# A change to a kernel

A Trainium2 kernel in raw Bass. Each change is traced through the code before it is run; then its result is given, and at the end why.

## The inputs

From the reference program:

~~~python
D_MODEL = 1024
BATCH = 1
SEQ = 1024
DEPTH = 1
DEC_BATCH = 8
DEC_SEQ = 4
PAST_LEN = 8192
PAGE_SIZE = 128
H_A = 4
HD_A = 128
D_A = H_A * HD_A
CONV_W = 4
GDN_CHUNK = 64
H_B = 4
DH_B = 64
D_B = H_B * DH_B
SGU_CHUNK = 128
H_C = 4
N_C = 64
D_C = H_C * N_C
RANK_W = 64
RANK_A = 64
RANK_G = 128
D_MIX = D_A + D_B + D_C
AB_SPLITS = (D_A, D_A, D_A, D_A, H_A, H_A, D_B, D_B)
C_SPLITS = (D_C, D_C, D_C, RANK_W, RANK_A, RANK_G)
C_OFF = sum(AB_SPLITS)
N_C_IN = sum(C_SPLITS)
N_IN = C_OFF + N_C_IN
N_GROUPS = 4
EXPERTS_PER_GROUP = 4
N_EXPERTS = N_GROUPS * EXPERTS_PER_GROUP
TOP_K_IN_GROUP = 2
D_FF_E = 512
NORM_EPS = 1e-6
LN_EPS = 1e-5
GN_EPS = 64e-5
kernel_name = "hymba_style_gdn_sgu_rwkv7_hmoe_step"
~~~

The reference program's inputs, by name, type and shape:

~~~text
x_prompt: float32 [1, 1024, 1024]
x_sample: float32 [8, 4, 1024]
state_gdn: float32 [1, 8, 4, 128, 128]
state_gdn_conv: float32 [1, 8, 3, 1536]
state_rwkv: float32 [1, 8, 4, 64, 64]
state_rwkv_shift: float32 [1, 8, 1024]
norm_mix: float32 [1, 1024]
norm_ffn: float32 [1, 1024]
norm_final: float32 [1024]
w_in: float32 [1, 1024, 3592]
gdn_conv_w: float32 [1, 4, 1536]
gdn_a_log: float32 [1, 4]
gdn_dt_bias: float32 [1, 4]
gdn_norm_w: float32 [1, 128]
sgu_ln_w: float32 [1, 256]
sgu_ln_b: float32 [1, 256]
sgu_w: float32 [1, 4, 128, 128]
sgu_b: float32 [1, 4, 128]
rwkv_mu: float32 [1, 1024]
rwkv_w0: float32 [1, 256]
rwkv_w_up: float32 [1, 64, 256]
rwkv_a0: float32 [1, 256]
rwkv_a_up: float32 [1, 64, 256]
rwkv_g_up: float32 [1, 128, 256]
rwkv_k_k: float32 [1, 256]
rwkv_k_a: float32 [1, 256]
rwkv_r_k: float32 [1, 4, 64]
rwkv_ln_w: float32 [1, 256]
rwkv_ln_b: float32 [1, 256]
w_out: float32 [1, 1024, 1024]
router_group_w: float32 [1, 1024, 4]
router_group_b: float32 [1, 4]
router_expert_w: float32 [1, 1024, 16]
router_expert_b: float32 [1, 16]
expert_w_gate: float32 [1, 16, 1024, 512]
expert_w_up: float32 [1, 16, 1024, 512]
expert_w_down: float32 [1, 16, 512, 1024]
~~~

## The kernel

This version passes the check below. Parts that the changes do not touch are left out, as marked.

~~~python
from contextlib import ExitStack
import math
import numpy as np
import concourse.bass as bass
from concourse import mybir
ds = bass.ds
F32 = mybir.dt.float32
U32 = mybir.dt.uint32
I32 = mybir.dt.int32
ALU = mybir.AluOpType
ACT = mybir.ActivationFunctionType
AX_X = mybir.AxisListType.X
P = 128
D = 1024
KD = D // P
SEQ = 1024
NT = SEQ // P
NB, TB = 8, 4
NS = NB * TB
NTOK = SEQ + NS
NEXT = NTOK + NB
TILES = NT + 1
# ... lines 23 to 38 left out
               ("rwkv_k_k", 2), ("rwkv_k_a", 2), ("rwkv_r_k", 2), ("rwkv_ln_w", 2), ("rwkv_ln_b", 2),
               ("gdn_norm_w", 1)):
    ROWS[_n] = (_at, _r)
    _at += _r
NROWS = _at
SEMS = """masks zeroed rows setupT cs sw small samp_w
x0 x1 rstd hn xT hT shift_out
# ... lines 46 to 55 stand in the diff
    return t * P
class Names(dict):
    __getattr__ = dict.__getitem__
class Ctx:
    def __init__(self, nc, stack):
        self.nc, self.stack = nc, stack
    def sb(self, name, *shape, dt=F32):
        return self.stack.enter_context(self.nc.sbuf_tensor(name, list(shape), dt))
def bc(ap, axis, n):
    u = ap.unsqueeze(axis)
    shape = list(u.shape)
    shape[axis] = n
    return u.to_broadcast(shape)
def make_masks(pool, m, s):
# ... lines 70 to 75 left out
    def sel(view, pattern, base, chm, op=ALU.is_ge, fill=0.0):
        g.affine_select(out=view, in_=view, compare_op=op, fill=fill, base=base, pattern=pattern,
# ... lines 78 to 117 left out
def build(nc, A, O, debug=None):
    with ExitStack() as root:
        root.enter_context(nc.allow_non_contiguous_dma(reason="small transposed parameters and state rows"))
        def sems(prefix, names):
            return Names(**{n: root.enter_context(nc.semaphore(prefix + n)) for n in names})
        s = sems("s_", SEMS)
        ps = root.enter_context(nc.psum_tensor("ps", [P, 8, 512], F32))
# ... lines 125 to 141 left out
        Q = Ctx(nc, persist)
# ... lines 143 to 151 left out
        pre = [Q.sb(f"pre_{u}", P, 3 + SEQ + NB * (3 + TB)) for u in range(2)]
# ... lines 153 to 161 left out
        T = Ctx(nc, p1)
        lora = T.sb("lora_up", P, DC)
        gup = T.sb("g_up", P, DC)
        hT = T.sb("hT", P, KD, NEXT)
# ... lines 166 to 169 left out
        with nc.Block() as block:
# ... lines 171 to 216 left out
            def _(pe):
# ... lines 218 to 227 left out
                def token_tile(i, u, n):
                    T_ = 2 * i + u
                    pe.wait_ge(s.hn, T_ + 3)
                    pe.wait_ge(s.hT, T_ + 1)
# ... lines 232 to 234 left out
                    last.then_inc(s.xT, 1)
# ... lines 236 to 244 left out
            def _(act):
                for n, (r0, r) in ROWS.items():
# ... lines 247 to 253 left out
                    act.dma_start(rowtab[r0:r0 + r, :], src).then_inc(s.rows, 16)
# ... lines 255 to 271 left out
            def _(dve):
                dve.sem_inc(s.hn, 2)
                dve.sem_inc(s.hT, 2)
                dve.sem_inc(s.xT, 2)
# ... lines 276 to 283 left out
                def norm(i, u, n, col):
                    T_ = 2 * i + u
                    dve.wait_ge(s.rstd, T_ + 1)
                    dve.wait_ge(s.xT, T_ + 1)
                    dve.tensor_scalar(hn[u][0:n, :], x[u][0:n, :], ssq[u][0:n, 0:1], None, ALU.mult).then_inc(s.hn, 1)
                    dve.wait_ge(s.xT, T_ + 3)
                    dve.tensor_tensor(hT[:, :, col], ps[:, 2 * u:2 * u + 2, :].rearrange("p a (k n) -> p (a k) n", n=P)[:, :, 0:n],
                                      bc(vec("norm_mix", 0, KD), 2, n), ALU.mult).then_inc(s.hT, 1)
# ... lines 292 to 300 left out
        acc = [acc2[:, u, :] for u in range(2)]
# ... lines 302 to 317 left out
        with nc.Block() as block:
# ... lines 319 to 334 left out
            def _(pool):
# ... lines 336 to 341 left out
                pool.dma_start(O["gdn_conv_sample"].rearrange("o b j c -> (o b j) c"), tails_rows[3:27, :]).then_inc(s.out_c, 16)
# ... lines 343 to 345 left out
            def _(pe):
                pe.sem_inc(s.pj, 2)
# ... lines 348 to 410 left out
            def _(act):
                act.sem_inc(s.pj_evac, 2)
                act.sem_inc(s.nrm_ln, 2)
# ... lines 414 to 423 left out
                with act.Fori(0, NPQ // 2) as i:
                    for u in range(2):
                        evac_conv(u, i)
                    for u in range(2):
                        act.wait_ge(s.conv, 2 * i + u + 3)
                        act.activation(qkv[:, ds(2 * i + u, 1), :], acc[u], ACT.Silu).then_inc(s.silu, 1)
# ... lines 430 to 460 left out
                act.sem_inc(s.pj_evac, 1)
# ... lines 462 to 502 left out
            def _(dve):
                dve.sem_inc(s.conv, 2)
                dve.sem_inc(s.mixd, 2)
                dve.sem_inc(s.nrm_done, 1)
# ... lines 507 to 509 left out
                dve.sem_inc(s.zeroed, 1)
                def conv(u, i):
# ... lines 512 to 515 left out
                    dve.wait_ge(s.silu, n + 1)
# ... lines 517 to 528 left out
                dve.sem_inc(s.silu, 2)
# ... lines 530 to 533 left out
                dve.sem_inc(s.tails, 1)
# ... lines 535 to 562 left out
                for c in range(2):
                    dve.tensor_tensor(cb[:, 2 + c, :], cb[:, 2 + c, :], acc[c], ALU.mult).then_inc(s.g_e, 1)
# ... lines 565 to 597 left out
        gc_rows = nc.dram_tensor("log_decay_rows", [NT * H, P], F32, kind="Internal").ap()
        gc_sample = nc.dram_tensor("sample_log_decay_rows", [H, NS], F32, kind="Internal").ap()
        spatial_gating(nc, O, sems("g_", SGU_SEMS), ps, m, ub, vbn, sguT, sgb, lnwb, gcum, gc_rows, gc_sample)
# ... lines 601 to 603 left out
        early = sems("pre_", "zz z s w".split())
        prompt_sems = Names(**{n: nc.alloc_semaphore(name="tp_" + n) for n in PROMPT_SEMS})
        prompt_stage(nc, A, O, prompt_sems, early, ps, m, g, gc_rows)
        nc.clear_and_free_semaphores(list(prompt_sems.values()))
        nc.all_engine_barrier()
        F = Ctx(nc, root)
        xy = F.sb("residual", P, TILES, D)
# ... lines 611 to 619 stand in the diff
            debug(nc, locals())
def spatial_gating(nc, O, sem, ps, m, ub, vbn, sguT, sgb, lnwb, gcum, gc_rows, gc_sample):
    with ExitStack() as st:
        T = Ctx(nc, st)
        vc = [T.sb(f"v_centred_{u}", P, 4, H, HC) for u in range(2)]
        sqv = [T.sb(f"v_squares_{u}", P, 4, H, HC) for u in range(2)]
        st4 = [T.sb(f"v_stats_{u}", P, 2, 4, H) for u in range(2)]
# ... lines 627 to 630 left out
        with nc.Block() as block:
            @block.tensor
            def _(pe):
                def transposes(i):
                    t0, k, n = batches[i]
                    b = 4 * (i % 2)
                    if i == 2:
                        pe.wait_ge(sem.vn, 1)
# ... lines 639 to 643 left out
                def mix(i):
                    t0, k, n = batches[i]
                    b = 4 * (i % 2) + 2
                    pe.wait_ge(sem.vn, i + 1)
# ... lines 648 to 676 left out
            def _(dve):
# ... lines 678 to 697 left out
                def scale(i):
# ... lines 699 to 709 left out
                    dve.tensor_tensor(c2, c2, bc(lnwb[0:n, 1, :], 1, k), ALU.add).then_inc(sem.vn, 1)
# ... lines 711 to 737 left out
            def _(sp):
                sp.wait_ge(sem.gcs, 1)
                sp.dma_start(gc_rows, gcr[:]).then_inc(sem.gco, 16)
                sp.dma_start(gc_sample, gcs[:]).then_inc(sem.gco, 16)
                sp.wait_ge(sem.vn, 3)
                sp.dma_start(O["chunk_v_sample"][0].rearrange("b t c -> (b t) c"),
                             vc[0][0:NS, 0].rearrange("p h d -> p (h d)")).then_inc(sem.rows_out, 16)
                sp.wait_ge(sem.rows_out, 16)
# ... lines 746 to 750 left out
def prompt_stage(nc, A, O, s, early, ps, m, g, gc_rows):
    with ExitStack() as st:
        B = Ctx(nc, st)
        sb = lambda name, *shape: B.sb("p_" + name, *shape)
# ... lines 755 to 762 left out
        S, XA, vnew = sb("S", P, H, P), sb("XA", P, H, P), sb("vnew", P, H, P)
# ... lines 764 to 793 left out
        with nc.Block() as block:
            @block.gpsimd
            def _(pool):
                def decays(e):
                    pool.wait_ge(s.scan, e + 1)
# ... lines 799 to 803 left out
                    pool.tensor_tensor(ax[:], ac[:], g.lw[:, :, cols(e)], ALU.subtract).then_inc(s.aex, 1)
                def keys(e):
                    pool.wait_ge(s.e123, e + 1)
# ... lines 807 to 810 left out
                    if e >= 2:
                        pool.wait_ge(s.y1, e - 1)
                    for j in range(2):
                        pool.tensor_tensor(KR[e % 2][:, j, 0, :], g.kk[j][:, cols(e)], ax[:, j, :], ALU.mult)
                    pool.tensor_tensor(KR[e % 2][:, :, 1, :], g.cb[:, 0:2, cols(e)], ac[:], ALU.mult).then_inc(s.krk, 1)
                def differences(e):
# ... lines 817 to 821 left out
                    last.then_inc(s.dtp, 1)
                def masked(e):
                    pool.wait_ge(s.dexp, e + 1)
# ... lines 825 to 828 left out
                pool.sem_inc(s.init, 1)
# ... lines 830 to 833 left out
                for t in range(-1, NT):
                    u, e = t + 1, t + 2
                    if t == NT - 1:
                        pool.memset(g.lw[:, :, 0:SEQ], 0.0).then_inc(early.zz, 1)
# ... lines 838 to 842 left out
                    if u < NT:
# ... lines 844 to 855 left out
                        pool.tensor_tensor(gq[u % 2][:], g.qkv[:, 0:4, cols(u)], gq[u % 2][:], ALU.mult).then_inc(s.kqd, 1)
# ... lines 857 to 1082 left out
            def _(act):
                def exps(e):
                    act.wait_ge(s.aex, e + 1)
# ... lines 1086 to 1093 left out
                    last.then_inc(s.e123, 1)
# ... lines 1095 to 1098 left out
                def decay_exps(e):
                    act.wait_ge(s.dtp, e + 1)
                    act.activation(at[e % 2][:], at[e % 2][:], ACT.Exp)
                    act.activation(gq[e % 2][:], gq[e % 2][:], ACT.Exp).then_inc(s.dexp, 1)
                exps(0)
                decay_exps(0)
                for t in range(-1, NT):
# ... lines 1106 to 1108 left out
                    if state:
                        act.wait_ge(s.xq, now)
                        act.activation(flat(XC[:]), ps[:, 5, 0:256], ACT.Copy).then_inc(s.xc, 1)
# ... lines 1112 to 1116 left out
                    if state:
                        act.wait_ge(s.pp, now)
                        act.activation(flat(PC[:]), ps[:, 5, 256:512], ACT.Copy, scale=-1.0).then_inc(s.pc, 1)
                    if prep:
                        act.wait_ge(s.tokT, nxt)
                        if state:
                            act.wait_ge(s.y1, now)
                        act.activation(tokKB[:].rearrange("p a b n -> p (a b n)"), ps[:, 0, :], ACT.Copy)
                        act.activation(flat(tokV[:]), ps[:, 1, 0:256], ACT.Copy).then_inc(s.tokc, 1)
# ... lines 1126 to 1138 left out
                    if prep:
                        act.wait_ge(s.trv, nxt)
                        if state:
                            act.wait_ge(s.X, now)
# ... lines 1143 to 1180 left out
            def _(dve):
                def scan(e):
                    if e >= 1:
                        dve.wait_ge(s.krk, e)
                    for j in range(2):
                        last = dve.tensor_tensor_scan(ac[:, j, :], m.ones[:], g.lw[:, j, cols(e)], 0.0, ALU.mult, ALU.add)
                    last.then_inc(s.scan, 1)
# ... lines 1188 to 1200 left out
                for t in range(-1, NT):
# ... lines 1202 to 1204 left out
                    if state:
# ... lines 1206 to 1209 left out
                        dve.tensor_tensor(XA[:], vtok[:], bank(4), ALU.subtract).then_inc(s.X, 1)
                        dve.wait_ge(s.vn, now)
                        dve.tensor_tensor(vnew[:], bank(4), bc(g.beta_all[:, t, :], 2, P), ALU.mult).then_inc(s.vnew, 1)
                        dve.wait_ge(s.zp, now)
                        dve.wait_ge(s.y1, now)
# ... lines 1215 to 1273 left out
            def _(sp):
# ... lines 1275 to 1279 left out
                sp.wait_ge(early.zz, 1)
                for h in range(H):
                    r = slice(64 * (h % 2), 64 * (h % 2) + 64)
                    for q in range(2):
                        sp.dma_start(z_in[r, q, :, h // 2, r], A["state_rwkv"][0, 4 * q:4 * q + 4, h].rearrange("b v k -> v b k")).then_inc(early.z, 16)
                sp.wait_ge(s.trv, NT)
                sp.wait_ge(s.trk, NT)
                sp.wait_ge(s.kqd, NT)
                sp.dma_start(g.qkv[:, 0:KD, 0:D], A["w_out"][0].rearrange("(k p) d -> p k d", p=P)).then_inc(early.w, 16)
                for h in range(H):
                    sp.dma_start(S_in[h], A["state_gdn"][0, :, h].rearrange("b k v -> k b v")).then_inc(early.s, 16)
                sp.wait_ge(s.Sup, NT)
                sp.dma_start(O["gdn_prompt"][0, 0].rearrange("h k v -> k h v"), S[:]).then_inc(s.out, 16)
                sp.wait_ge(s.fin, 1)
                for x in range(2):
# ... lines 1295 to 1308 stand in the diff
    tokm = g.bb[:, 1, 0:SEQ].rearrange("p (x b v) -> p x b v", x=2, b=NB)
    h2T = [g.kk[u][:, 0:D].rearrange("p (k n) -> p k n", k=KD) for u in range(2)]
    h2 = [g.cb[:, u, 0:D] for u in range(2)]
    mix = [g.zg[:, k, :] for k in range(4)] + [g.ub[:, k, :] for k in range(2)] + [g.cb[:, 6 + k, :] for k in range(2)]
    sm = slice(SEQ, NTOK)
    order = list(range(NT - 1)) + [NT, NT - 1]
# ... lines 1315 to 1317 left out
    W = NG + NE
    with ExitStack() as st:
        T = Ctx(nc, st)
        ssq = [T.sb(f"ffn_ssq_{u}", P, 2) for u in range(2)]
        wr = T.sb("w_router", P, KD, NG + NE)
        rb = T.sb("router_bias", P, NG + NE)
        L = T.sb("logits", P, TILES, NG + NE)
# ... lines 1325 to 1331 left out
        sel = T.sb("choice_onehot", P, 2, TILES, NE)
        sel2 = T.sb("choice_product", P, 2, TILES, NE)
        sels = T.sb("chosen", P, TILES, NE)
        rank = T.sb("rank", P, TILES, NE)
        ntile, incl, first = (T.sb(k, P, NE) for k in ("r_nslots", "r_incl", "r_first_slot"))
        rk, fk, sk, fl = (T.sb(k, P, 2, TILES) for k in ("r_rank", "r_choice_first", "r_slot", "r_slots_before"))
        ids = T.sb("quarter_rows", P, TILES)
# ... lines 1339 to 1344 stand in the diff
        mk = T.sb("s_masks", P, 171)
        RW, LEV0, EYE, SEQM, FM = mk[:, 0:64], mk[:, 64:96], mk[:, 96:128], mk[:, 128:136], mk[:, 136:168]
        BETA, GC, KDF = mk[:, 168:169], mk[:, 169:170], mk[:, 170:171]
        wide = lambda a: g.cb[:, 3, a * P:a * P + P]
        kdec, Xs, vnew, on, sj = (wide(a) for a in range(5))
        gch, eg, egn = (wide(a).rearrange("p (h n) -> p h n", h=H) for a in range(5, 8))
# ... lines 1351 to 1365 left out
        def x_tile(i):
            return xy[0:NS, NT, :] if order[i] == NT else xy[:, order[i], :]
        with nc.Block() as block:
            @block.sync
            def _(sp):
                sp.dma_start(gch, gc_sample.partition_broadcast(P)).then_inc(s.gql, 16)
                for h in range(H):
                    sp.dma_start(gct[q[h], :], gc_sample[h, :].partition_broadcast(NS)).then_inc(s.gql, 16)
                sp.dma_start(xy[:, 0:2, :], A["x_prompt"][0, 0:2 * P].rearrange("(t p) d -> p t d", p=P)).then_inc(s.x0, 16)
                sp.dma_start(wr[:, :, 0:NG], A["router_group_w"][0].rearrange("(k p) c -> p k c", p=P)).then_inc(s.wr, 16)
                sp.dma_start(wr[:, :, NG:NG + NE], A["router_expert_w"][0].rearrange("(k p) c -> p k c", p=P)).then_inc(s.wr, 16)
                sp.dma_start(rb[:, 0:NG], A["router_group_b"][0].partition_broadcast(P)).then_inc(s.wr, 16)
                sp.dma_start(rb[:, NG:NG + NE], A["router_expert_b"][0].partition_broadcast(P)).then_inc(s.wr, 16)
                sp.dma_start(xy[:, 2:NT, :], A["x_prompt"][0, 2 * P:SEQ].rearrange("(t p) d -> p t d", p=P)).then_inc(s.x1, 16)
                sp.dma_start(xy[0:NS, NT, :], A["x_sample"].rearrange("b t d -> (b t) d")).then_inc(s.x1, 16)
# ... lines 1381 to 1388 stand in the diff
                out_rows(6)
                out_rows(7)
                sp.wait_ge(s.zof, 1)
                for h in range(H):
                    for a in range(2):
                        sp.dma_start(O["rwkv_sample"][0, 4 * a:4 * a + 4, h].rearrange("b v k -> v b k"), zin[r[h], a, :, h // 2, r[h]]).then_inc(s.st_out, 16)
                out_rows(LAST)
                wgu, wd = expert_weight_buffers(g)
                sp.wait_ge(s.out, 2 * TILES)
                load_gate_up(sp, A, wgu[0], 0, moe_sems.g0)
                sp.wait_ge(s.st_out, 16 * 3 * H)
                load_down(sp, A, wd[0], 0, moe_sems.d0)
                sp.wait_ge(s.h2p, TILES)
                sp.wait_ge(s.h2o0, 16 * ((TILES + 1) // 2))
# ... lines 1403 to 1413 stand in the diff
                pool.memset(qbm[:], 0.0)
                pool.wait_ge(s.e123, 1)
                pool.tensor_tensor(KB[:, :, 0, :], g.cb[:, 2:4, sm], e2[:], ALU.mult)
                pool.tensor_tensor(KB[:, :, 1, :], g.bb[:, :, sm], e2[:], ALU.mult).then_inc(s.krb, 1)
                for j in range(2):
                    pool.tensor_tensor(KR[:, j, 0, :], g.kk[j][:, sm], ax[:, j, :], ALU.mult)
# ... lines 1420 to 1424 left out
                last.then_inc(s.krk, 1)
                pool.wait_ge(s.eg, 1)
                pool.tensor_tensor(windows(kbm[:]), by_seq(g.qkv[:, 4:8, sm]), by_seq(egn), ALU.mult)
                pool.tensor_tensor(windows(qbm[:]), by_seq(g.qkv[:, 0:4, sm]), by_seq(eg), ALU.mult).then_inc(s.kqd, 1)
                pool.wait_ge(s.tokc, 1)
                pool.tensor_tensor(tokm[:, 0], bc(tok[:, 2, :], 1, NB), bc(SEQM, 2, HC), ALU.mult)
                pool.wait_ge(s.pc, 1)
                pool.tensor_tensor(tokm[:, 1], bc(PC, 1, NB), bc(SEQM, 2, HC), ALU.mult).then_inc(s.tokm, 1)
                pool.wait_ge(s.vnew, 1)
                pool.tensor_tensor(vm, bc(vnew, 1, NB), bc(SEQM, 2, P), ALU.mult).then_inc(s.vm, 1)
# ... lines 1435 to 1444 left out
            def _(pe):
# ... lines 1446 to 1452 left out
                def transposes(i):
                    n, u = rows(i), i % 2
                    pe.wait_ge(s.h2, i + 1)
                    if i >= 1:
                        pe.wait_ge(s.hT, i)
# ... lines 1458 to 1461 left out
                def router(i):
                    n, u = rows(i), i % 2
                    pe.wait_ge(s.hT, i + 1)
# ... lines 1465 to 1469 left out
                def state_in():
                    pe.wait_ge(pre.z, 16 * 2 * H)
# ... lines 1472 to 1475 left out
                    last.then_inc(s.zt, 1)
                def masks_by_head():
                    pe.wait_ge(s.i4, 1)
                    pe.wait_ge(s.zc, 1)
# ... lines 1480 to 1488 left out
                    last.then_inc(s.mk, 1)
                def grams_a():
                    pe.wait_ge(s.zc, 2)
# ... lines 1492 to 1496 left out
                    last.then_inc(s.gA, 1)
                def grams_c():
                    pe.wait_ge(s.krk, 1)
                    pe.wait_ge(s.zc, 4)
# ... lines 1501 to 1507 left out
                    last.then_inc(s.gC, 1)
# ... lines 1509 to 1513 left out
                def flip():
                    pe.wait_ge(s.tt1, 1)
                    by_block(lambda x, h: TT1[q[h], x, :], lambda x, h: m.ident[q[h], q[h]], 0).then_inc(s.fl, 1)
                def level_y():
                    pe.wait_ge(s.t1, 1)
                    by_block(lambda x, h: LT[q[h], x, :], lambda x, h: T1[q[h], x, :], 64).then_inc(s.yl, 1)
                def level_t():
                    pe.wait_ge(s.ym, 1)
                    by_block(lambda x, h: Ym[q[h], x, :], lambda x, h: TT1[q[h], x, :], 128).then_inc(s.wl, 1)
                def residuals():
                    pe.wait_ge(s.kqd, 1)
                    pe.wait_ge(pre.s, 16 * H)
# ... lines 1526 to 1530 left out
                    last.then_inc(s.X, 1)
                    pe.wait_ge(s.tokc, 1)
# ... lines 1533 to 1537 left out
                    last.then_inc(s.xq, 1)
                def solves():
                    pe.wait_ge(s.tt2, 1)
                    pe.wait_ge(s.Xc, 1)
                    for h in range(H):
                        last = pe.matmul(ps[q[h], 7, P:2 * P], TT2[q[h], 0, :], Xs[q[h], :], start=True, stop=True)
                    last.then_inc(s.vn, 1)
                    pe.wait_ge(s.xc, 1)
                    for h in range(H):
                        last = pe.matmul(ps[q[h], 6, HC:2 * HC], TT2[q[h], 1, :], XC[q[h], :], start=True, stop=True)
                    last.then_inc(s.pp, 1)
                def outputs():
                    pe.wait_ge(s.vnew, 1)
# ... lines 1551 to 1556 left out
                    pe.wait_ge(s.pc, 1)
                    pe.wait_ge(s.kdc, 1)
# ... lines 1559 to 1598 left out
                pe.wait_ge(pre.w, 16)
# ... lines 1600 to 1652 left out
                pe.matmul(ps[:, 5, TILES * NE:2 * TILES * NE], m.ones[:], cols, start=True, stop=True).then_inc(s.rl, 1)
# ... lines 1654 to 1659 left out
            def _(act):
# ... lines 1661 to 1673 left out
                def to_channels(i):
# ... lines 1675 to 1680 left out
                    last.then_inc(s.hT, 1)
                act.wait_ge(s.zt, 1)
                for a in range(4):
                    act.activation(g.cb[:, 4 + a // 2, (a % 2) * 512:(a % 2) * 512 + 512], ps[:, 4 + a, :], ACT.Copy).then_inc(s.zc, 1)
                act.wait_ge(s.aex, 1)
# ... lines 1686 to 1688 left out
                act.activation(ax[:], ax[:], ACT.Exp, scale=DECAY).then_inc(s.e123, 1)
                act.wait_ge(s.gql, 16 * (H + 1))
                act.activation(eg, gch, ACT.Exp)
                act.drain()
                act.activation(egn, eg, ACT.Copy, scale=-1.0).then_inc(s.eg, 1)
                act.wait_ge(s.dtp, 1)
                act.activation(at, at, ACT.Exp).then_inc(s.dexp, 1)
                act.wait_ge(s.gAd, 1)
                act.activation(kdec, ps[:, 5, 128:256], ACT.Copy, scale=KDF).then_inc(s.kdc, 1)
                act.wait_ge(s.gCd, 1)
                act.activation(tok.rearrange("p x k -> p (x k)"), ps[:, 6, 128:320], ACT.Copy).then_inc(s.tokc, 1)
                norm(0)
                act.wait_ge(s.fl, 1)
                act.activation(T1.rearrange("p x n -> p (x n)"), ps[:, 4, 0:64], ACT.Copy).then_inc(s.t1, 1)
# ... lines 1703 to 1706 left out
                act.wait_ge(s.X, 1)
                act.activation(Xs, ps[:, 7, 0:P], ACT.Copy).then_inc(s.Xc, 1)
                act.wait_ge(s.xq, 1)
                act.activation(XC, ps[:, 6, 0:HC], ACT.Copy).then_inc(s.xc, 1)
                act.wait_ge(s.pp, 1)
                act.activation(PC, ps[:, 6, HC:2 * HC], ACT.Copy, scale=-1.0).then_inc(s.pc, 1)
# ... lines 1713 to 1750 left out
            def _(dve):
# ... lines 1752 to 1762 left out
                last.then_inc(s.scan, 1)
# ... lines 1764 to 1790 left out
                dve.wait_ge(s.mk, 1)
                dve.tensor_copy(mk[:], ps[:, 4, 0:171]).then_inc(s.mkc, 1)
                dve.drain()
                dve.wait_ge(s.gql, 16 * (H + 1))
                dve.tensor_scalar(at, gct, GC, 0.0, ALU.subtract, ALU.min).then_inc(s.dtp, 1)
                dve.wait_ge(s.dexp, 1)
                dve.tensor_tensor(at, at, RW[:, NS:2 * NS], ALU.mult)
                dve.drain()
                dve.wait_ge(s.gA, 1)
                dve.scalar_tensor_tensor(LT[:, 0, :], ps[:, 5, 32:64], BETA, at, ALU.mult, ALU.mult)
                dve.tensor_tensor(atq, ps[:, 5, 0:32], at, ALU.mult).then_inc(s.gAd, 1)
                residual(0, 1)
                dve.wait_ge(s.gC, 1)
                dve.tensor_tensor(MR.rearrange("p a n -> p (a n)"), ps[:, 6, 0:64], RW, ALU.mult)
                dve.tensor_copy(LT[:, 1, :], ps[:, 6, 64:96])
                dve.tensor_tensor(LB, ps[:, 6, 96:128], RW[:, NS:2 * NS], ALU.mult).then_inc(s.gCd, 1)
# ... lines 1807 to 1809 left out
                dve.tensor_tensor(TT1, bc(EYE, 1, 2), tl, ALU.subtract).then_inc(s.tt1, 1)
# ... lines 1811 to 1814 left out
                dve.wait_ge(s.yl, 1)
                dve.tensor_tensor(Ym, ps[:, 4, 64:128].rearrange("p (x n) -> p x n", x=2), bc(FM, 1, 2), ALU.mult).then_inc(s.ym, 1)
# ... lines 1817 to 1819 left out
                dve.wait_ge(s.wl, 1)
                dve.tensor_tensor(TT2, TT1, ps[:, 4, 128:192].rearrange("p (x n) -> p x n", x=2), ALU.subtract).then_inc(s.tt2, 1)
# ... lines 1822 to 1824 left out
                dve.wait_ge(s.vn, 1)
                dve.tensor_scalar(vnew, ps[:, 7, P:2 * P], BETA, None, ALU.mult).then_inc(s.vnew, 1)
# ... lines 1827 to 1874 left out
                def step(f, *a):
                    r = f(*a)
                    dve.drain()
                    return r
# ... lines 1879 to 1895 left out
                step(dve.tensor_tensor, w2[:], w2[:], w1[:], ALU.subtract)
                dve.sem_inc(s.rt, 1)
                dve.wait_ge(s.ex, 2)
                step(dve.tensor_reduce, den[:], ex[:], AX_X, ALU.add)
                step(dve.tensor_scalar, w1[:], w2[:], 1.0, None, ALU.add)
                step(dve.tensor_tensor, den[:], den[:], w1[:], ALU.mult)
                step(dve.reciprocal, w1[:], den[:])
                step(dve.tensor_tensor, w2[:], w2[:], w1[:], ALU.mult)
                for c, w in enumerate((w1, w2)):
                    dve.tensor_copy(route.w[:, c, :], w[:].rearrange("p t o -> p (t o)"))
                step(dve.tensor_scalar, oh[:, NT, :], oh[:, NT, :], valid[:], None, ALU.mult)
# ... lines 1907 to 1911 left out
                before = ps[:, 5, 0:TILES * NE].rearrange("p (t e) -> p t e", e=NE)
                total = ps[:, 5, TILES * NE:2 * TILES * NE].rearrange("p (t e) -> p t e", e=NE)
                by_expert = lambda a: a.rearrange("p t e -> p e t")
                step(dve.tensor_copy, tote[:], by_expert(total))
                step(dve.tensor_tensor_scan, cume[:].rearrange("p e t -> p (e t)"), restart[:].rearrange("p e t -> p (e t)"),
                     tote[:].rearrange("p e t -> p (e t)"), 0.0, ALU.mult, ALU.add)
                dve.tensor_scalar(ntile[:], cume[:, :, TILES - 1], 1.0 / ROWS_SLOT, -(ROWS_SLOT + 1.0) / (2 * ROWS_SLOT), ALU.mult, ALU.add)
# ... lines 1919 to 1925 stand in the diff
                step(dve.tensor_reduce, rk[:], sel2[:], AX_X, ALU.add)
                dve.tensor_scalar(fl[:], rk[:], 1.0 / ROWS_SLOT, -(ROWS_SLOT - 1.0) / (2 * ROWS_SLOT), ALU.mult, ALU.add)
                step(dve.tensor_tensor, sel2[:].rearrange("p c t e -> p (c t) e"), sel[:].rearrange("p c t e -> p (c t) e"),
                     bc(first[:], 1, 2 * TILES), ALU.mult)
                dve.tensor_scalar(fl[:], fl[:], ROUND, None, ALU.add)
                step(dve.tensor_reduce, fk[:], sel2[:], AX_X, ALU.add)
                step(dve.tensor_scalar, fl[:], fl[:], -ROUND, None, ALU.add)
                dve.tensor_tensor(sk[:], fl[:], fk[:], ALU.add)
                step(dve.scalar_tensor_tensor, fl[:], fl[:], -float(ROWS_SLOT), rk[:], ALU.mult, ALU.add)
                pairs = lambda a: a[:].rearrange("p c t -> p (c t)")
                dve.tensor_tensor(Bcol, bc(iota[:, 0:TABLE], 1, 2 * TILES), bc(pairs(sk), 2, TABLE), ALU.is_equal)
                step(dve.tensor_tensor, Arow, bc(iota[:, 0:ROWS_SLOT], 1, 2 * TILES), bc(pairs(fl), 2, ROWS_SLOT), ALU.is_equal)
                by_choice = Arow.rearrange("p (c t) n -> p c t n", c=2)
                for c in range(2):
                    last = dve.tensor_tensor(by_choice[:, c], by_choice[:, c], bc(ids[:], 2, ROWS_SLOT), ALU.mult)
                last.then_inc(s.rt, 1)
                dve.scalar_tensor_tensor(rk[:], fk[:], float(ROWS_SLOT), rk[:], ALU.mult, ALU.add)
# ... lines 1943 to 1949 stand in the diff
                dve.wait_ge(s.rl, 2)
                dve.tensor_scalar(route.token[:], ps[:, 6, 0:TABLE], quad[:], None, ALU.add)
def expert_weight_buffers(g):
    flat, cbf, zgf = (b[:].rearrange("p a n -> p (a n)") for b in (g.qkv, g.cb, g.zg))
    wgu = [b[:, 0:2 * KD * FF].rearrange("p (x k f) -> p x k f", x=2, k=KD) for b in (flat, cbf)]
    wd = [b.rearrange("p (k d) -> p k d", d=D) for b in (flat[:, 2 * KD * FF:2 * KD * FF + FF * KD], zgf[:, 0:FF * KD])]
    return wgu, wd
def load_gate_up(sp, A, buf, e, sem):
    for x, name in enumerate(("expert_w_gate", "expert_w_up")):
        sp.dma_start(buf[:, x], A[name][0, ds(e, 1)].rearrange("o (k p) f -> p (o k) f", p=P)).then_inc(sem, 16)
def load_down(sp, A, buf, e, sem):
    sp.dma_start(buf, A["expert_w_down"][0, ds(e, 1)].rearrange("o (k p) d -> p (o k) d", p=P)).then_inc(sem, 16)
def experts(nc, A, s, ps, m, g, route, h2_rows, y_rows):
    with ExitStack() as st:
        T = Ctx(nc, st)
        QD, QF = D // 4, FF // 4
# ... lines 1966 to 1977 stand in the diff
        with nc.Block() as block:
# ... lines 1979 to 1985 stand in the diff
                    for u in range(2):
                        q = bound(sp, 2 * i + u - 1)
                        sp.wait_ge(s.gu, q)
# ... lines 1989 to 2031 stand in the diff
                def gate_up(q, u):
                    pe.wait_ge(s.xT, q + 1)
                    for k in range(KD):
                        for c in range(4):
                            last = pe.matmul(gu_bank[c4[c], 0:2 * QF].rearrange("p (x f) -> p x f", x=2), xT[:, k % 2, k // 2, :],
                                             wgu[u][:, :, k, c * QF:c * QF + QF], start=(k == 0), stop=(k == KD - 1))
                    last.then_inc(s.gu, 1)
                def down_before(q, u, loads):
                    pe.wait_ge(in_d[u], 16 * loads)
                    pe.wait_ge(s.hT, q)
                    pe.wait_ge(s.acc, q)
                    for k in range(4):
                        for c in range(4):
                            last = pe.matmul(y_bank[c4[c], 0:QD], heT[:, c4[k]], wd[u][:, k, c * QD:c * QD + QD], start=(k == 0), stop=(k == 3))
                    last.then_inc(s.down, 1)
                def hidden(q):
                    pe.wait_ge(s.he, q + 1)
                    pe.transpose(hT_bank[:, 0:QF], he[:], m.ident[:]).then_inc(s.hTp, 1)
                def expert(i, u, first=False):
# ... lines 2051 to 2093 stand in the diff
                nf = g.vec("norm_ffn", 0, KD).rearrange("p (c s) -> p s c", s=2)
                def channels(q):
                    dve.wait_ge(s.xTp, q + 2)
                    dve.tensor_tensor(xT[:], xT_bank[:, 0:2 * P].rearrange("p (s c t) -> p s c t", s=2, c=4), bc(nf, 3, ROWS_SLOT),
# ... lines 2098 to 2106 stand in the diff
    with ExitStack() as st:
        T = Ctx(nc, st)
        flat = g.qkv[:].rearrange("p a n -> p (a n)")
        wrow, junk = flat[:, 0:D], flat[:, D:2 * D]
        rows = [[flat[:, (2 + 2 * b + c) * D:(3 + 2 * b + c) * D] for c in range(2)] for b in range(3)]
        got = (s.c0, s.c1, s.c2)
        ssq = T.sb("final_ssq", P, TILES, 2)
        with nc.Block() as block:
            @block.gpsimd
            def _(pool):
                for t in range(TILES):
                    n = P if t < NT else NS
                    if t >= 3:
                        pool.wait_ge(s.used, t - 2)
                    for c in range(2):
                        pool.indirect_dma_start(rows[t % 3][c][0:n], None, y_rows,
                                                bass.IndirectOffsetOnAxis(ap=route.slot[0:n, c, t:t + 1], axis=0)).then_inc(got[t % 3], 16)
            @block.sync
            def _(sp):
                sp.dma_start(wrow, A["norm_final"].partition_broadcast(P)).then_inc(s.w, 16)
                for t in range(TILES):
                    sp.wait_ge(s.y, t + 1)
                    dst = O["y_prompt"][0, t * P:t * P + P, :] if t < NT else O["y_sample"].rearrange("b t d -> (b t) d")
                    sp.dma_start(dst, xy[0:(P if t < NT else NS), t, :]).then_inc(s.out, 16)
                sp.wait_ge(s.out, 16 * TILES)
            @block.scalar
            def _(act):
                act.preload_act_table_set(LNEXP)
                for t in range(TILES):
                    n = P if t < NT else NS
                    act.drain()
                    act.wait_ge(s.used, t + 1)
# ... lines 2139 to 2144 left out
            def _(dve):
                def add(t):
# ... lines 2147 to 2152 left out
                    last.then_inc(s.used, 1)
                dve.wait_ge(s.w, 16)
                add(0)
                for t in range(TILES):
# ... lines 2157 to 2160 left out
                    dve.scalar_tensor_tensor(xy[0:n, t, :], xy[0:n, t, :], ssq[0:n, t, 0:1], wrow[0:n], ALU.mult, ALU.mult).then_inc(s.y, 1)
# ... lines 2162 to 2193 left out
~~~

## The check

Each version is built for the chip and then run in the instruction-level simulator with its race detector on. The run must end, and the outputs must be finite and agree with the reference within bounds. A version can fail by a data race, a semaphore race, a deadlock, NaN or inf, wrong values, a read of memory that it has not written, or a refusal by the build. The simulator fills memory that was never written with NaN and refuses most reads of bytes that still belong to an earlier tile. The race detector takes semaphore waits and drains, with what follows from them, as order. Queue order serves between TensorE's matmuls and transposes, except in the row-tile case below; on another engine it does not order a compute instruction's write after an earlier compute instruction's read, whatever the distance. It also counts as data races, when nothing orders them, two engines on one PSUM bank and 32-partition quadrant, reads included; two matmuls from different row tiles of one tiling mode into one bank and quadrant; and two Pool instructions in which different Q7 cores both read or both write the same 16 partitions, the cores being counted from each operand's start partition. A wait on an engine's compute instruction covers its earlier compute instructions. Most reads of SBUF or PSUM bytes last written under another tensor's name are refused, padding included.

## Change 1, to the kernel above

~~~diff
--- before.py
+++ after.py
@@ -46,10 +46,11 @@
 w0 w1 pj pj_evac conv silu mixd sq nrm nrm_ln rs nrm_done gt_sb gt_T gt_ready
 gb g_e tails tails_sb out_c drv""".split()
 SGU_SEMS = "vT var rstd vn mix vout rows_out gcT gcs gco".split()
-MOE_SEMS = "g0 g1 d0 d1 r0 r1 r2 r3 xg xTp xT gu silu he hTp hT down acc yout zero fill filled".split()
+MOE_SEMS = "g0 g1 d0 d1 r0 r1 r2 r3 ix xg xTp xT gu silu he hTp hT down acc y0 y1 y2 y3".split()
 FIN_SEMS = "w c0 c1 c2 used rstd y out".split()
-ROWS_SLOT, SLOTS, RING = 32, 82, 4
-TABLE = SLOTS + RING + 2
+ROWS_SLOT, SLOTS, RING = 32, 96, 4
+ROUNDS = (SLOTS + 1) // RING + 1
+TABLE = ROUNDS * RING + RING
 ROUND = 1.5 * 2.0 ** 23
 NE, NG, EPG, FF = 16, 4, 4, 512
 def tokens(t):
@@ -611,9 +612,9 @@
         route = Names(w=F.sb("choice_weights", P, 2, TILES), slot=F.sb("choice_slots", P, 2, TILES, dt=U32),
                       token=F.sb("slot_rows", P, TABLE, dt=U32), first=F.sb("first_slot", P, NE + 3, dt=U32))
         h2_rows = nc.dram_tensor("h2_rows", [NTOK, D], F32, kind="Internal").ap()
-        y_rows = nc.dram_tensor("expert_rows", [(SLOTS + 1) * ROWS_SLOT, D], F32, kind="Internal").ap()
+        y_rows = nc.dram_tensor("expert_rows", [ROUNDS * RING * ROWS_SLOT, D], F32, kind="Internal").ap()
         moe_sems = sems("e_", MOE_SEMS)
-        output_stage(nc, A, O, sems("o_", TAIL_SEMS), early, moe_sems, ps, m, g, xy, route, h2_rows, gc_sample)
+        output_stage(nc, A, O, sems("o_", TAIL_SEMS), early, moe_sems, ps, m, g, xy, route, h2_rows, y_rows, gc_sample)
         experts(nc, A, moe_sems, ps, m, g, route, h2_rows, y_rows)
         combine(nc, A, O, sems("f_", FIN_SEMS), g, xy, route, y_rows)
         if debug:
@@ -1295,14 +1296,14 @@
                     r = slice(64 * x, 64 * x + 64)
                     sp.dma_start(O["rwkv_prompt"][0, 0].rearrange("(c x) v k -> x v c k", x=2)[x], Zp[r, :, r]).then_inc(s.out, 16)
                 sp.wait_ge(s.out, 16 * 3)
-TAIL_SEMS = """i4 gql mk mkc zt zc scan aex e123 krb krk eg kqd dtp dexp gA gAd kdc gC gCd tokc tt1 fl t1 yl ym wl tt2 X xq Xc xc vn pp vnew pc
+TAIL_SEMS = """zeros zf i4 gql mk mkc zt zc scan aex e123 krb krk eg kqd dtp dexp gA gAd kdc gC gCd tokc tt1 fl t1 yl ym wl tt2 X xq Xc xc vn pp vnew pc
 o y on ysc yn oT bon yT sout tokm vm sc dS Sup dz zadd zdec zo zof st_out w x0 x1 wr wrn out x2 h2 h2p hT h2o0 h2o1 lg lgd rl rt ex""".split()
 def sample_views(g):
     S = [g.qkv[:, 8 + h, 0:SEQ].rearrange("p (b v) -> p b v", b=NB) for h in range(H)]
     zin = g.lw[:, :, 0:SEQ].rearrange("p q (b c k) -> p q b c k", b=4, c=2)
     Z = g.cb[:, 4:6, 0:SEQ].rearrange("p q (b c k) -> p q b c k", b=4, c=2)
     return S, zin, Z
-def output_stage(nc, A, O, s, pre, moe_sems, ps, m, g, xy, route, h2_rows, gc_sample):
+def output_stage(nc, A, O, s, pre, moe_sems, ps, m, g, xy, route, h2_rows, y_rows, gc_sample):
     wo = g.qkv[:, 0:KD, 0:D]
     S, zin, Z = sample_views(g)
     vm = g.bb[:, 0, 0:SEQ].rearrange("p (b v) -> p b v", b=NB)
@@ -1339,6 +1340,7 @@
         quad, back = T.sb("column_group", P, 1), T.sb("rows_behind", P, 1)
         tote, cume, restart = (T.sb(k, P, NE, TILES) for k in ("r_tile_counts", "r_count_before", "r_restart"))
         fours = T.sb("r_fours", P, 1)
+        zeros = T.sb("zero_rows", P, D)
         Arow = g.ub[:].rearrange("p a n -> p (a n)")[:, 0:2 * TILES * ROWS_SLOT].rearrange("p (a n) -> p a n", n=ROWS_SLOT)
         Bcol = g.bb[:].rearrange("p a n -> p (a n)")[:, 0:2 * TILES * TABLE].rearrange("p (a n) -> p a n", n=TABLE)
         i4, l4 = T.sb("ident_by_head", NS, H, NS), T.sb("lev1_by_head", NS, H, NS)
@@ -1381,8 +1383,12 @@
                 def out_rows(i):
                     sp.wait_ge(s.h2, i + 1)
                     sp.dma_start(h2_rows[where(i), :], h2[i % 2][0:rows(i), :]).then_inc((s.h2o0, s.h2o1)[i % 2], 16)
+                blank = y_rows.rearrange("(z p a) d -> z p a d", z=5, p=P)
                 for i in range(6):
                     out_rows(i)
+                    if i < 5:
+                        sp.wait_ge(s.zeros, 1)
+                        sp.dma_start(blank[i], bc(zeros[:], 1, ROUNDS * RING * ROWS_SLOT // (5 * P))).then_inc(s.zf, 16)
                 sp.wait_ge(s.Sup, 2)
                 for h in range(H):
                     sp.dma_start(O["gdn_sample"][0, :, h].rearrange("b k v -> k b v"), S[h]).then_inc(s.st_out, 16)
@@ -1403,11 +1409,13 @@
                 sp.wait_ge(s.h2o1, 16 * (TILES // 2))
                 load_gate_up(sp, A, wgu[1], 1, moe_sems.g1)
                 load_down(sp, A, wd[1], 1, moe_sems.d1)
+                sp.wait_ge(s.zf, 16 * 5)
             @block.gpsimd
             def _(pool):
                 pool.tensor_copy(i4[:], bc(m.ident[0:NS, 0:NS], 1, H))
                 pool.tensor_copy(l4[:], bc(m.lev[0:NS, 1, 0:NS], 1, H)).then_inc(s.i4, 1)
                 pool.memset(krm[:], 0.0)
+                pool.memset(zeros[:], 0.0).then_inc(s.zeros, 1)
                 pool.wait_ge(s.scan, 1)
                 pool.tensor_tensor(ax[:], ac[:], g.lw[:, :, sm], ALU.subtract).then_inc(s.aex, 1)
                 pool.memset(kbm[:], 0.0)
@@ -1919,7 +1927,7 @@
                 step(dve.tensor_tensor, tote[:], cume[:], tote[:], ALU.subtract)
                 dve.tensor_scalar(ntile[:], ntile[:], ROUND, None, ALU.add)
                 step(dve.tensor_tensor, by_expert(rank[:]), by_expert(before), tote[:], ALU.add)
-                step(dve.tensor_scalar, ntile[:], ntile[:], 1.0 - ROUND, 1.0, ALU.add, ALU.max)
+                step(dve.tensor_scalar, ntile[:], ntile[:], 1.0 - ROUND, 2.0, ALU.add, ALU.max)
                 dve.tensor_tensor_scan(incl[:], m.ones[:, 0:NE], ntile[:], 0.0, ALU.mult, ALU.add)
                 step(dve.tensor_tensor, sel2[:], sel[:], bc(rank[:], 1, 2), ALU.mult)
                 dve.tensor_tensor(first[:], incl[:], ntile[:], ALU.subtract)
@@ -1943,7 +1951,7 @@
                 dve.memset(route.first[:, 0:1], 0)
                 dve.tensor_copy(route.first[:, 1:NE + 1], first[:])
                 dve.tensor_copy(route.first[:, NE + 1:NE + 2], incl[:, NE - 1:NE])
-                step(dve.tensor_scalar, fours[:], incl[:, NE - 1:NE], 0.25, -0.375, ALU.mult, ALU.add)
+                step(dve.tensor_scalar, fours[:], incl[:, NE - 1:NE], 1.0 / RING, (2.0 - RING + 1.0) / (2 * RING), ALU.mult, ALU.add)
                 dve.tensor_copy(route.slot[:], rk[:])
                 step(dve.tensor_scalar, fours[:], fours[:], ROUND, None, ALU.add)
                 dve.tensor_scalar(route.first[:, NE + 2:NE + 3], fours[:], 1.0 - ROUND, None, ALU.add)
@@ -1966,12 +1974,11 @@
         ring = [T.sb(f"gathered_{r}", P, QD) for r in range(RING)]
         idx = T.sb("gather_rows", P, RING, dt=U32)
         xg = T.sb("slot_quarters", P, QD)
-        zeros = T.sb("zero_rows", P, QD)
         xT = T.sb("slot_T", P, 2, 4, ROWS_SLOT)
         sl, he, heT = (T.sb(n, P, QF) for n in ("slot_silu", "slot_hidden", "slot_hidden_T"))
-        y = T.sb("slot_out", P, QD)
+        y = [T.sb(f"slot_out_{r}", P, QD) for r in range(RING)]
         wgu, wd = expert_weight_buffers(g)
-        in_gu, in_d, in_ring = (s.g0, s.g1), (s.d0, s.d1), (s.r0, s.r1, s.r2, s.r3)
+        in_gu, in_d, in_ring, out_y = (s.g0, s.g1), (s.d0, s.d1), (s.r0, s.r1, s.r2, s.r3), (s.y0, s.y1, s.y2, s.y3)
         c4 = [slice(ROWS_SLOT * c, ROWS_SLOT * c + ROWS_SLOT) for c in range(4)]
         gu_bank, xT_bank, hT_bank, y_bank = (ps[:, b, :] for b in range(4))
         quarter_rows = h2_rows.rearrange("t (c f) -> (t c) f", c=4)
@@ -1979,7 +1986,9 @@
             def bound(eng, e):
                 return eng.value_load(route.first[0:1, ds(e + 1, 1)], min_val=0, max_val=SLOTS)
             def all_slots(eng):
-                return eng.value_load(route.first[0:1, NE + 1:NE + 2], min_val=NE, max_val=SLOTS)
+                return eng.value_load(route.first[0:1, NE + 1:NE + 2], min_val=2 * NE, max_val=SLOTS)
+            def rounds(eng):
+                return eng.value_load(route.first[0:1, NE + 2:NE + 3], min_val=1, max_val=ROUNDS)
             @block.sync
             def _(sp):
                 with sp.Fori(1, NE // 2) as i:
@@ -1989,43 +1998,35 @@
                         load_gate_up(sp, A, wgu[u], 2 * i + u, in_gu[u])
                         sp.wait_ge(s.down, q)
                         load_down(sp, A, wd[u], 2 * i + u, in_d[u])
-                used = all_slots(sp)
-                sp.wait_ge(s.zero, 1)
-                with sp.Fori(0, SLOTS + 1 - used) as r:
-                    sp.dma_start(y_rows[ds((SLOTS - r) * ROWS_SLOT, ROWS_SLOT), :].rearrange("t (c f) -> (t c) f", c=4), zeros[:]).then_inc(s.fill, 16)
-                    sp.wait_ge(s.fill, 16 * (r + 1))
-                    sp.sem_inc(s.filled, 1)
             @block.gpsimd
             def _(pool):
-                def rows_of(r, q):
-                    pool.tensor_copy(idx[:, r:r + 1], route.token[:, ds(q, 1)])
                 def gather(r):
-                    pool.drain()
                     pool.indirect_dma_start(ring[r][:], None, quarter_rows,
                                             bass.IndirectOffsetOnAxis(ap=idx[:, r:r + 1], axis=0)).then_inc(in_ring[r], 16)
-                for r in range(RING):
-                    rows_of(r, r)
+                pool.tensor_copy(idx[:, 0:RING - 1], route.token[:, 0:RING - 1])
+                pool.drain()
+                for r in range(RING - 1):
                     gather(r)
-                pool.memset(zeros[:], 0.0)
-                pool.drain()
-                pool.sem_inc(s.zero, 1)
-                fours = pool.value_load(route.first[0:1, NE + 2:NE + 3], min_val=1, max_val=SLOTS // RING + 1)
-                with pool.Fori(0, fours) as i:
+                n = rounds(pool)
+                with pool.Fori(0, n) as i:
                     for r in range(RING):
-                        q = RING * i + r
+                        q, ahead = RING * i + r, (r + RING - 1) % RING
                         pool.wait_ge(in_ring[r], 16 * (i + 1))
                         pool.wait_ge(s.xTp, q + 1)
-                        rows_of(r, q + RING)
+                        pool.tensor_copy(idx[:, ahead:ahead + 1], route.token[:, ds(q + RING - 1, 1)])
                         pool.tensor_copy(xg[:], ring[r][:]).then_inc(s.xg, 1)
-                        gather(r)
-                for r in range(RING):
-                    pool.wait_ge(in_ring[r], 16 * (fours + 1))
-                pool.sem_inc(s.zero, 1)
+                        pool.drain()
+                        gather(ahead)
+                for r in range(RING - 1):
+                    pool.wait_ge(in_ring[r], 16 * (n + 1))
+                pool.sem_inc(s.ix, 1)
             @block.tensor
             def _(pe):
                 pe.sem_inc(s.xTp, 1)
-                def rows_in(q):
+                def rows_in(q, first=False):
                     pe.wait_ge(s.xg, q + 1)
+                    if not first:
+                        pe.wait_ge(s.xT, q)
                     for a in range(2):
                         last = pe.transpose(xT_bank[:, a * P:a * P + P], xg[:, a * P:a * P + P], m.ident[:])
                     last.then_inc(s.xTp, 1)
@@ -2051,43 +2052,51 @@
                     q0, q1 = bound(pe, 2 * i + u), bound(pe, 2 * i + u + 1)
                     pe.wait_ge(in_gu[u], 32 * (i + 1))
                     gate_up(q0, u)
-                    rows_in(q0 + 1)
                     if not first:
                         down_before(q0, 1 - u, i + u)
+                    rows_in(q0 + 2)
                     hidden(q0)
                     with pe.Fori(q0 + 1, q1) as q:
                         gate_up(q, u)
-                        rows_in(q + 1)
                         down_before(q, u, i + 1)
+                        rows_in(q + 2)
                         hidden(q)
-                rows_in(0)
+                rows_in(0, first=True)
+                rows_in(1)
                 expert(0, 0, first=True)
                 expert(0, 1)
                 with pe.Fori(1, NE // 2) as i:
                     for u in range(2):
                         expert(i, u)
-                down_before(all_slots(pe), 1, NE // 2)
+                last = all_slots(pe)
+                down_before(last, 1, NE // 2)
+                pe.wait_ge(s.down, last)
                 pe.sem_inc(s.xTp, RING)
+                pe.sem_inc(s.gu, RING + 2)
+                pe.sem_inc(s.down, RING + 2)
             @block.scalar
             def _(act):
-                act.sem_inc(s.yout, 16)
+                for r in range(RING):
+                    act.sem_inc(out_y[r], 16)
                 act.sem_inc(s.acc, 1)
                 def silu(q):
                     act.wait_ge(s.gu, q + 1)
                     act.activation(sl[:], gu_bank[:, 0:QF], ACT.Silu).then_inc(s.silu, 1)
-                def rows_out(q):
+                def rows_out(q, r, before):
                     act.wait_ge(s.down, q + 1)
-                    act.wait_ge(s.yout, 16 * (q + 1))
-                    act.activation(y[:], y_bank[:, 0:QD], ACT.Copy).then_inc(s.acc, 1)
+                    act.wait_ge(out_y[r], 16 * before)
+                    act.activation(y[r][:], y_bank[:, 0:QD], ACT.Copy).then_inc(s.acc, 1)
                     act.wait_ge(s.acc, q + 2)
-                    act.dma_start(y_rows[ds(q * ROWS_SLOT, ROWS_SLOT), :].rearrange("t (c f) -> c t f", c=4), y[:]).then_inc(s.yout, 16)
-                total = all_slots(act)
+                    act.dma_start(y_rows[ds(q * ROWS_SLOT, ROWS_SLOT), :].rearrange("t (c f) -> c t f", c=4), y[r][:]).then_inc(out_y[r], 16)
+                n = rounds(act)
                 silu(0)
-                with act.Fori(1, total) as q:
-                    silu(q)
-                    rows_out(q - 1)
-                rows_out(total - 1)
-                act.wait_ge(s.yout, 16 * (total + 1))
+                with act.Fori(0, n) as i:
+                    for r in range(RING):
+                        q = RING * i + r
+                        silu(q + 1)
+                        rows_out(q, r, i + 1)
+                for r in range(RING):
+                    act.wait_ge(out_y[r], 16 * (n + 1))
                 act.sem_inc(s.silu, 1)
             @block.vector
             def _(dve):
@@ -2098,9 +2107,10 @@
                                       ALU.mult).then_inc(s.xT, 1)
                 channels(0)
                 with dve.Fori(0, all_slots(dve)) as q:
+                    dve.wait_ge(s.gu, q + 1)
+                    channels(q + 1)
                     dve.wait_ge(s.silu, q + 1)
                     dve.tensor_tensor(he[:], sl[:], gu_bank[:, QF:2 * QF], ALU.mult).then_inc(s.he, 1)
-                    channels(q + 1)
                     dve.wait_ge(s.hTp, q + 1)
                     dve.tensor_copy(heT[:], hT_bank[:, 0:QF]).then_inc(s.hT, 1)
 def combine(nc, A, O, s, g, xy, route, y_rows):
~~~

### Trace

1. Hunks in order.
- Constants: `SLOTS` 82→96, new `ROUNDS = 97//4 + 1 = 25`, `TABLE` 88→104. Semaphores `zero fill filled yout` go; `ix y0..y3` come.
- `y_rows` has 25·4·32 = 3200 rows and is passed to `output_stage`.
- `TAIL_SEMS` gains `zeros zf`. SBUF `zero_rows` [P, 1024] moves to `output_stage`; SP sends five blank DMAs and waits on `zf`; Pool does the memset.
- Router: at least 2 slots per expert, and a new `fours` formula.
- `experts`: four `slot_out` tiles; the SP fill loop goes; Pool gathers three ahead; PE works two slots ahead and pads its counters; ACT runs in rounds; DVE calls `channels` before `he`.

2. Are 96 slots enough? There are 2·1056 = 2112 choices. With 15 experts at the floor of 2 slots, 30 slots are taken, and one expert would need ceil(2112/32) = 66. The sum 96 is the extreme, and an expert cannot even hold that many. The floor of 2 slots per expert alone gives at least 32, which agrees with `min_val=2 * NE`.

3. Is the round count right? `fours` = total/4 − 1/8, rounded, plus 1. Total 32: 7.875→8→9. 33: 8.125→9. 34: 8.375→9. 35: 8.625→9→10. 96: 23.875→24→25. No value is a tie, since the fractions are odd eighths. So 4n − total lies in {4, 3, 2, 5}: always at least 2 and at most 5. The maximum is `ROUNDS`.

4. Shapes that grew. `Bcol` takes 18·104 = 1872 elements. `g.bb` is sliced by `sm` up to 1056 in each of two rows, so it holds at least 2112. `ps[:, 6, 0:TABLE]` is 104 columns of a 512-column bank. The width of `iota` is in left-out lines; no fault can be shown from it. Token index `q + 3` reaches 102 < 104. ACT's last row block is 99, ending at row 3200. `blank` has 5·128·5 = 3200 rows, and `bc(zeros[:], 1, 5)` is [P, 5, D], which matches `blank[i]`. The source repeats through a zero step, which the Trainium skill's DMA page allows for a source.

5. Who writes `zeros` before SP reads it? `pool.memset(zeros[:], 0.0).then_inc(s.zeros, 1)` comes before Pool's first wait, and SP has `sp.wait_ge(s.zeros, 1)`. Five DMAs each add 16, and `sp.wait_ge(s.zf, 16 * 5)` ends SP's stream, so the rows have landed and the tile is free before the experts' block writes `y_rows`. SBUF grows by 4 KiB there and by 2 KiB net in `experts`; the totals cannot be formed from the printed lines.

6. Pool gather ring by hand. Before the loop, idx columns 0–2 are written, drained, and rings 0–2 fetched.
- q=0: waits `r0` ≥ 16 and `xTp` ≥ 1, writes idx column 3, copies ring 0 to `xg`, drains, gathers ring 3.
- q=1: waits `r1`, writes idx column 0. Could the first gather still be reading that column? Its completion was awaited at q=0. Ring 0's copy was drained at q=0, so refilling it is safe.
- Middle, q=4i: `ahead`=3; ring 3 was awaited and copied at q−1. Same order.
- End: rings 0–2 have n+1 gathers and are awaited at 16(n+1); ring 3 has n, the last awaited at r=3.

`xg` overwrite at q waits `xTp` ≥ q+1, which is the initial 1 plus q `rows_in` calls, so transpose q−1 has read it.

7. PE lookahead. `rows_in(0)`, `rows_in(1)`, then `rows_in(q+2)` for q up to total−1: total+2 calls in all. Pool supplies 4n ≥ total+2 `xg` increments. `rows_in(q)` rewrites `xT_bank` after `pe.wait_ge(s.xT, q)`, i.e. after `channels(q-1)` read it. `channels(q+1)` needs `xTp` ≥ q+3, which is `rows_in(q+1)`. The last call, `rows_in(total+1)`, needs `xT` total+1, which DVE's last trip gives with `channels(total)`.

8. DVE order changed, so `xT` no longer implies `he`. Can `gate_up(q+1)` overwrite bank 0 while DVE's `he` product for q reads it? `gate_up` waits only on `xT` ≥ q+2, given before `he`. On PE, though, `hidden(q)` stands before `gate_up(q+1)` and holds `pe.wait_ge(s.he, q + 1)`. This orders it, and `silu(q)`'s read too, since `he` waits on `silu`. The other new hazard is `channels(q+1)` overwriting SBUF `xT` while `gate_up(q)` reads it: `dve.wait_ge(s.gu, q + 1)` orders that.

9. Other reuse. `sl`: `silu(q+1)` waits `gu` q+2, whose matmuls follow PE's wait on `he` q+1. `he`: DVE awaited `hTp` q one trip earlier. `heT`: DVE's copy waits `hTp` q+1, and `hidden(q)` follows `down_before(q)`, so its matmuls are covered. `hT_bank`: `down_before(q)` waited `hT` q before `hidden(q)`. `y_bank`: `down_before(q)` waits `acc` q = 1 + (q−1), so slot q−2 is evacuated.

10. ACT rounds. Does `silu(q+1)` before `rows_out(q)` lock with PE? `down_before(q+1)` needs `acc` q+1, from `rows_out(q-1)`, which stands behind `silu(q)`, met by `gate_up(q)`. No circle. `y[r]`: 16 initially, wait 16(i+1), so the i earlier DMAs have landed; the activation is awaited by `acc` ≥ q+2 before its DMA. One DMA is in flight per semaphore, and the end waits 16(n+1).

11. The tail. `down_before(last)` brings `down` to total, and `pe.wait_ge(s.down, last)` covers the earlier PE instructions before the three increments, so padding cannot mix with pending increments. `xTp`: total+3+4 = total+7; Pool needs 4n ≤ total+5. `gu`: total+6; ACT needs 4n+1 ≤ total+6, met exactly at total=35. `down`: total+6 against 4n ≤ total+5. The surplus `silu` reads bank 0 after `hT` total, so DVE's read has ended; the surplus copies read written `y_bank` data, and their rows lie past any assigned slot.

12. SP's weight loads wait `gu` and `down` at q = the first slot of expert 2i+u−1, below total, so padding does not release them early. The fill loop and every printed wait on `zero`, `fill` and `filled` went together. `ix` has no printed waiter, which harms nothing. Semaphores grow by three.

13. Weighing: no counter falls short and no buffer is reused unordered. The riskiest new access is `gate_up(q+1)` into `gu_bank` after the DVE swap, closed by `pe.wait_ge(s.he, q + 1)` in `hidden`. What remains is the unseen `iota` width and the space in `output_stage`, neither of which shows a fault. The forecast is a pass.

Verdict before the run: it passes the check (chance of passing: 84 in 100).

### Result

The version passed the check.

## Why change 1 passed

A near version failed with a semaphore race:

~~~text
SemaphoreRace: PE (I-8694) waits for semaphore $159 e_xg >= 77, which can be met by Pool (I-8044) (incremented it to 77) and also by Pool (I-8059) (incremented it to 78): on hardware the wait may pass after either.
~~~

From that version to this one (the hunks that bear on the fault; 9 others are left out):

~~~diff
--- before.py
+++ after.py
@@ -1997,7 +2004,6 @@
                     pool.indirect_dma_start(ring[r][:], None, quarter_rows,
                                             bass.IndirectOffsetOnAxis(ap=idx[:, r:r + 1], axis=0)).then_inc(in_ring[r], 16)
-                pool.sem_inc(s.xg, 1)
-                pool.tensor_copy(idx[:, 0:RING - 1], route.token[:, 0:RING - 1]).then_inc(s.ix, 1)
-                pool.wait_ge(s.ix, 1)
+                pool.tensor_copy(idx[:, 0:RING - 1], route.token[:, 0:RING - 1])
+                pool.drain()
                 for r in range(RING - 1):
                     gather(r)
@@ -2008,17 +2014,16 @@
                         pool.wait_ge(in_ring[r], 16 * (i + 1))
                         pool.wait_ge(s.xTp, q + 1)
-                        pool.tensor_copy(idx[:, ahead:ahead + 1], route.token[:, ds(q + RING - 1, 1)]).then_inc(s.ix, 1)
+                        pool.tensor_copy(idx[:, ahead:ahead + 1], route.token[:, ds(q + RING - 1, 1)])
                         pool.tensor_copy(xg[:], ring[r][:]).then_inc(s.xg, 1)
-                        pool.wait_ge(s.ix, q + 2)
-                        pool.wait_ge(s.xg, q + 1)
+                        pool.drain()
                         gather(ahead)
                 for r in range(RING - 1):
                     pool.wait_ge(in_ring[r], 16 * (n + 1))
-                pool.sem_inc(s.xg, 1)
+                pool.sem_inc(s.ix, 1)
             @block.tensor
             def _(pe):
                 pe.sem_inc(s.xTp, 1)
                 def rows_in(q, first=False):
-                    pe.wait_ge(s.xg, q + 2)
+                    pe.wait_ge(s.xg, q + 1)
                     if not first:
                         pe.wait_ge(s.xT, q)
~~~

The place most easily broken is the count on `xg`. PE's `rows_in(q)` waits `s.xg >= q + 1`, and Pool's copy into `xg` for q is the increment that makes q + 1. Copy q + 1 stands behind `pool.wait_ge(s.xTp, q + 2)`, met only after the transposes of `rows_in(q)` or the padding after them, so no later increment can meet the same wait. After the loop Pool increments only `s.ix`, which no printed line waits on.

In the near version a `pool.sem_inc(s.xg, 1)` came first, `rows_in(q)` waited q + 2, and another `pool.sem_inc(s.xg, 1)` followed the loop. Value 77 is 1 + 76, so n = 19 if the last copy made it. The wait for 77 is `rows_in(75)`, the last call if total is 74. Each copy stands behind `pool.wait_ge(s.xTp, q + 1)` there too, so 78 cannot come from another copy: I-8044 is the last copy (77) and I-8059 the trailing increment (78). Between the two, Pool waited only on `s.ix`, `s.xg` and `in_ring`, none of which PE raises in the printed lines, so nothing ordered the trailing increment after PE's wait. Nor was it ordered after the last copy: `pool.wait_ge(s.xg, q + 1)` did not cover copy q, which made q + 2, and the wait on `s.ix` covered only the index copy before it. The message gives the rule: a wait that two unordered increments can meet is a race.

The nine hunks left out also differ; the message shows nothing about them.

On a chip. No chip run of this version is shown, and a pass in the simulator leaves that open.

The trace in hindsight. The forecast was right. Recounted: 4n − total is 4, 3, 2, 5 for totals 32 to 35; `xTp` ends at total + 7, `gu` and `down` at total + 6.

Steps 6 and 7 carry most of it: the copy at q is held by `xTp >= q + 1`, and 4n copies cover total + 2 calls. The trace did not ask whether a second increment could meet PE's last `xg` wait; it noted only that `ix` has no printed waiter. Step 13 ranked `gate_up(q+1)` as riskiest, a place that the near run does not point to.

The pass settles in the simulator the doubts on space and the `iota` width, which rested on left-out lines.

To carry over. When a counted handshake gets an extra increment after its loop, check whether the consumer's last wait, or else the increments that this wait counts, are ordered before it; if neither is, order it behind them with a wait or an explicit drain, or put it on a semaphore that nobody waits on.
